# Transformer forward pass with three attention mixers and modulated feed-forward blocks

A Trainium2 kernel in Tile, and a series of changes to it. Each change is traced through the code, then its result is given.

The kernel keeps the activations as eight [128, 512] tiles `X` and passes them through `mixer_a`, `ffn_a`, `mixer_sb`, `mixer_dsa` and two runs of `ffn_conv`, with each large matmul done as three passes over hi and lo float32r halves. PSUM is shared out by tag: three "mm" banks, two "sc", one "po" and one two-bank "tt" tile. The modulation columns `self.mod`, `self.A` and `self.bsh` are produced by the generator `ada_steps`, which each `next` in `self.step` advances, mostly by one reduction and one load through a single "ada" buffer, between the feed-forward slabs. `attend` interleaves the score blocks of the next head pair, the value product of the current pair and a `filler` of projections, and `queue` chains its matmuls in code order. Dependencies between tiles and slots order nearly everything else, so a value must be written in the code before the line that reads it.

## The inputs

The reference program's inputs, by name, type and shape:

~~~text
x: float32 [1, 512, 1024]
p: float32 [1, 1, 512, 256]
ln_pre_mix: float32 [1, 1024]
w_in: float32 [1, 1024, 2560]
sgu_ln_g: float32 [1, 128]
sgu_ln_b: float32 [1, 128]
w_spatial: float32 [1, 4, 128, 128]
b_spatial: float32 [1, 4, 128]
attn_out_norm: float32 [1, 512]
sgu_out_norm: float32 [1, 512]
w_out: float32 [1, 1024, 1024]
ln_post_mix: float32 [1, 1024]
ln_pre_ffn: float32 [1, 1024]
w_gate_up: float32 [1, 1024, 5632]
w_down: float32 [1, 2816, 1024]
ln_post_ffn: float32 [1, 1024]
w_pe_gate: float32 [1, 1024, 1024]
b_pe_gate: float32 [1, 1024]
w_pe_proj: float32 [1, 256, 1024]
c_2: float32 [1, 1024]
ada_w_2: float32 [2, 1024, 6144]
ada_b_2: float32 [2, 6144]
norm_mix_2: float32 [2, 1024]
norm_ffn_2: float32 [2, 1024]
sb_w_in_2: float32 [1, 1024, 3072]
sb_w_out_2: float32 [1, 1024, 1024]
dsa_w_in_2: float32 [1, 1024, 2760]
dsa_q_norm_2: float32 [1, 128]
dsa_k_norm_2: float32 [1, 128]
dsa_w_uv_2: float32 [1, 16, 128, 64]
dsa_w_out_2: float32 [1, 1024, 1024]
rel_bias_2: float32 [32, 16]
ffn_w_up_2: float32 [2, 1024, 5632]
ffn_conv_w_2: float32 [2, 3, 5632]
ffn_conv_b_2: float32 [2, 5632]
ffn_w_down_2: float32 [2, 2816, 1024]
~~~

## The kernel

This version passes the check below. Parts that the changes do not touch are left out, as marked.

~~~python
import math
from contextlib import ExitStack
import concourse.bass as bass
import concourse.tile as tile
from concourse import mybir
F32 = mybir.dt.float32
F32R = mybir.dt.float32r
BF16 = mybir.dt.bfloat16
AF = mybir.ActivationFunctionType
ALU = mybir.AluOpType
PSUM = bass.MemoryType.PSUM
P = 128
S = 512
NB = S // P
D = 1024
KD = D // P
DFF = 2816
KF = DFF // P
EPS = 1e-6
NEG = -1e30
SENT = -3.0e38
TOPK = 128
AH, SBH, DH, IH = 8, 16, 16, 8
UNIT = 1024
BANKS = {"mm": 3, "sc": 2, "po": 1}
COLS = {}
# ... lines 27 to 36 left out
NCOLS = _n
def t5_buckets():
    out = []
    for n in range(S):
        if n < 16:
            out.append(n)
        else:
            v = 16 + int(math.log(n / 16) / math.log(128 / 16) * 16)
            out.append(min(v, 31))
    return out
class K:
    def __init__(self, tc, a, stop=99):
        self.tc, self.nc, self.a, self.stop = tc, tc.nc, a, stop
        self.n = 0
        self.turn = 0
        self.last = None
    def t(self, pool, shape, dt=F32, tag="t", bufs=None):
        self.n += 1
        return pool.tile(list(shape), dt, name=f"{tag}_{self.n}", tag=tag, bufs=bufs)
    def order(self, on):
        self.last = [] if on else None
    def queue(self, ins):
        if self.last is not None:
            for before in self.last:
                self.tc.add_manual_dep(ins.ins, before.ins.name,
                                       mybir.DependencyInfo(mybir.DependencyClass.NoSync, mybir.DependencyReason.DATA),
                                       reason="issue order")
            self.last = [ins]
    def matmul(self, *args, **kw):
        self.queue(self.nc.tensor.matmul(*args, **kw))
    def transpose(self, *args):
        self.queue(self.nc.tensor.transpose(*args))
    def unit(self, src, widths=(512, 512), eng=None):
        nc = self.nc
        n = sum(widths)
        raw = self.t(self.wp, [P, UNIT], F32, "raw", bufs=4)
        nc.sync.dma_start(raw[:, :n], src[:, :n])
        out, c = [], 0
        for w in widths:
            hi = self.t(self.wp, [P, 512], F32R, "whi", bufs=7)
            lo = self.t(self.wp, [P, 512], F32R, "wlo", bufs=7)
            nc.scalar.copy(hi[:, :w], raw[:, c:c + w])
            (eng or nc.vector).tensor_sub(lo[:, :w], raw[:, c:c + w], hi[:, :w].bitcast(F32))
            out.append((hi, lo))
            c += w
        return out
    def mm3(self, out, wh, wl, xh, xl, start, stop):
        mm = self.matmul
        mm(out, wl, xh, start=start, stop=False)
        mm(out, wh, xh, start=False, stop=False)
        mm(out, wh, xl, start=False, stop=stop)
# ... lines 88 to 102 left out
    def slabs(self, pss, parts, xs, m=P, per=4, ks=None, n=None):
        for _ in self.slab_steps(pss, parts, xs, m, per, ks, n):
            pass
# ... lines 106 to 117 left out
    def tokmajor(self, pss, srcs, xs):
        for _ in self.tok_steps(pss, srcs, xs):
            pass
# ... lines 121 to 132 left out
    def bank(self, tag):
        return self.t(self.pp, [P, S], F32, tag, bufs=BANKS[tag])
    def any_ps(self):
        self.turn = (self.turn + 1) % 5
        return self.bank("sc" if self.turn > 2 else "mm")
    def mm_ps(self):
        return self.bank("mm")
    def sc_ps(self):
        return self.bank("sc")
    def tr_ps(self):
        return self.t(self.pp, [P, 2, S], F32, "tt", bufs=1)[:, 0, :]
    def four(self):
        return [self.bank("mm"), self.bank("mm"), self.bank("mm"), self.bank("po")]
    def add_square(self, acc, src, pool=None, tag="acc", eng=None):
        if acc is None:
            return self.square(src, self.t(pool or self.sp, [P, S], F32, tag, bufs=1))
        (eng or self.nc.gpsimd).tensor_add(acc, acc, self.square(src))
        return acc
    def square(self, src, out=None):
        sq = self.t(self.sp, [P, S], F32, "sq", bufs=2) if out is None else out
        self.nc.scalar.activation(sq, src, AF.Square)
        return sq
    def rsqrt(self, x, tag="rc", bufs=3, scale=1.0, pool=None):
        nc = self.nc
        n = x.shape[-1]
# ... lines 158 to 170 left out
    def stats(self, src, ones, out=None):
        rc = self.norm_cols(src, ones)
        return rc, self.norm_rows(rc, out)
    def norm_cols(self, src, ones):
        nc = self.nc
        pc = self.tr_ps()
        for tb in range(NB):
            self.matmul(pc[:, tb:tb + 1], src[:, tb * P:(tb + 1) * P], ones[:, 0:1], start=True, stop=True)
        ms = self.t(self.sp, [P, NB], F32, "ms", bufs=2)
        nc.vector.tensor_scalar(ms, pc[:, :NB], EPS, None, op0=ALU.add)
        rc = self.t(self.sp, [P, NB], F32, "rc", bufs=3)
        nc.gpsimd.tensor_tensor(rc, ms, self.mhalf[:, :NB], op=ALU.pow)
        return rc
    def norm_rows(self, rc, out=None):
# ... lines 185 to 191 left out
        if out == "bc":
            R = self.t(self.cp, [P, D], F32, "bc", bufs=1)[:, :S]
        else:
            R = self.t(self.sp, [P, S], F32, "R", bufs=1) if out is None else out
        nc.vector.tensor_copy(R, pb)
        return R
    def split(self, src, i, kind="h", pool=None):
        pool = pool or self.xp
        hi = self.t(pool, [P, S], F32R, f"{kind}h{i}", bufs=1)
        lo = self.t(pool, [P, S], F32R, f"{kind}l{i}", bufs=1)
        self.nc.scalar.copy(hi, src)
        self.nc.vector.tensor_sub(lo, src, hi.bitcast(F32))
        return hi, lo
    def split_scaled(self, src, col, i, kind="h", pool=None):
        pool = pool or self.xp
        tags = (f"hl{2 * i}", f"hl{2 * i + 1}") if kind == "hl" else (f"{kind}h{i}", f"{kind}l{i}")
        hi, lo = (self.t(pool, [P, S], F32R, tag, bufs=1) for tag in tags)
        self.nc.scalar.activation(hi, src, AF.Copy, scale=col)
        self.nc.vector.scalar_tensor_tensor(lo, src, col, hi.bitcast(F32), op0=ALU.mult, op1=ALU.subtract)
        return hi, lo
    def col(self, name, i=0):
        c = COLS[name] + i
        return self.consts[:, c:c + 1]
    def build(self):
        tc, nc, a = self.tc, self.nc, self.a
        with ExitStack() as ctx:
            cp = ctx.enter_context(tc.tile_pool(name="const", bufs=1))
            self.wp = ctx.enter_context(tc.tile_pool(name="w", bufs=1))
            self.xp = ctx.enter_context(tc.tile_pool(name="x", bufs=1))
            self.sp = ctx.enter_context(tc.tile_pool(name="small", bufs=1))
            self.dp = ctx.enter_context(tc.tile_pool(name="dram", bufs=1, space=bass.MemoryType.DRAM))
            self.pp = ctx.enter_context(tc.tile_pool(name="banks", bufs=1, space=PSUM))
            self.cp = cp
            X = [self.t(self.xp, [P, S], F32, f"X{k}") for k in range(KD)]
# ... lines 226 to 245 left out
            self.c_row = self.dp.tile([1, D], F32, name="c_row", tag="c_row")
# ... lines 247 to 251 left out
            X, M, R = self.mixer_a(X)
# ... lines 253 to 270 left out
    def dump(self, X):
        for k in range(KD):
            self.nc.sync.dma_start(self.a["out"][:, k], X[k])
    def mixer_a(self, X):
        tc, nc, a = self.tc, self.nc, self.a
        xs = []
        def take(k):
            if k:
                nc.sync.dma_start(X[k], a["x"][:, k])
            xs.append(self.split_scaled(X[k], self.col("ln_pre_mix", k), k))
            return xs[k]
        with ExitStack() as ctx:
            mp = ctx.enter_context(tc.tile_pool(name="mixa", bufs=1))
            gctx = ctx.enter_context(ExitStack())
            pm2 = gctx.enter_context(tc.tile_pool(name="gate", bufs=1))
# ... lines 286 to 294 left out
            V = []
# ... lines 296 to 326 left out
            RB = self.t(pm2, [P, 4, P], F32, "RB")
# ... lines 328 to 353 left out
            at = ctx.enter_context(tc.tile_pool(name="atta", bufs=1))
# ... lines 355 to 357 left out
            def project(i, j):
                ps = self.mm_ps()
                yield from self.slab_steps([ps], [self.unit(w0[12 + 2 * i + j])], xs)
                if j == 0:
                    self.stack_q(qs[i % 2], ps, -0.125, R0)
                else:
                    ks[i] = self.stack_k(at, ps, R0)
            bias = {}
            def block(h, qb):
# ... lines 367 to 369 left out
                L = (qb + 1) * P
# ... lines 371 to 376 left out
                return self.softmax(at, sb, nm, L, -1.0)
            def av(i, A):
                o, tr, mul = self.av(at, A, lambda kb, h: V[kb][:, (2 * i + h) * 64:(2 * i + h + 1) * 64], nc.scalar.copy)
                def end():
                    if i < 2:
                        ms[i] = self.split_scaled(o, self.col("attn_out_norm", i), i, "m", mp)
                    else:
                        ms[i] = self.split_scaled(o, self.col("attn_out_norm", i), i, "hl")
                    aacc[0] = self.add_square(aacc[0], o)
                return tr, mul, end
            M, macc = [], None
            def filler():
                for j in (1, 0):
                    yield from project(1, j)
                    yield
                rc = self.norm_cols(sacc, self.ones512)
                for i in (2, 3):
                    for j in (1, 0):
                        yield from project(i, j)
                        if i == 2 and j == 1:
                            Rs = self.norm_rows(rc, self.t(mp, [P, S], F32, "sacc", bufs=1))
                        yield
                for n in range(8):
                    ps = self.mm_ps()
                    yield from self.slab_steps([ps], [self.unit(a["w_out"][n][:, 512:], (512,))], ms[4:])
                    m = self.t(self.xp, [P, S], F32, f"hh{n}", bufs=1)
                    nc.vector.tensor_mul(m, ps, Rs)
                    M.append(m)
                    yield
# ... lines 406 to 431 left out
        _, R = self.stats(macc, self.ones1k, out="bc")
        return X, M, R
    def attend(self, pairs, block, av, filler, budget, ahead=0):
        A = None
        self.order(True)
        for _ in range(ahead):
            next(filler, None)
        for i in range(-1, pairs):
            nxt, n = [[], []], budget[i + 1]
            if i >= 0:
                tr, mul, end = av(i, A)
            for s in range(8):
                if i + 1 < pairs:
                    nxt[s // NB].append(block(2 * i + 2 + s // NB, s % NB))
                if i >= 0 and s % 2:
                    tr(s // 2)
                    if s > 1:
                        mul(s // 2 - 1)
                for _ in range((s + 1) * n // 8 - s * n // 8):
                    next(filler, None)
            if i >= 0:
                mul(NB - 1)
                end()
            A = nxt
        for _ in filler:
            pass
        self.order(False)
    def stack_q(self, out, src, scale, R=None):
        nc = self.nc
        if R is not None:
            f = self.t(self.sp, [P, S], F32, "sq", bufs=2)
            nc.vector.scalar_tensor_tensor(f, src, scale, R, op0=ALU.mult, op1=ALU.mult)
            src, scale = f, 1.0
        for h in range(2):
            hs, other = slice(h * 64, h * 64 + 64), slice(64 - h * 64, 128 - h * 64)
            nc.scalar.activation(out[hs, h, :], src[hs], AF.Copy, scale=scale)
            nc.vector.scalar_tensor_tensor(out[other, h, :], src[hs], scale, out[hs, h, :].bitcast(F32),
                                           op0=ALU.mult, op1=ALU.subtract)
    def stack_k(self, pool, src, R=None):
# ... lines 471 to 481 left out
        return k
    def stacked(self, ps, q, k, h, qb, stop=True):
        n = max((qb + 1) * P, 256)
        for j in (1, 0):
            self.matmul(ps[:, :n], q[:, h, qb * P:(qb + 1) * P], k[:, h % k.shape[1], j, :n], start=j == 1, stop=stop and j == 0)
    def post(self, X, M, R, k):
        self.nc.vector.tensor_mul(M[k], M[k], R)
        self.nc.vector.tensor_add(X[k], X[k], M[k])
    def dilated_bias(self, pool, keep):
# ... lines 491 to 505 left out
        t2 = self.t(pool, [P, S], F32, "lt2")
        nc.vector.tensor_scalar(base, cnt, 0.0, 1e30, op0=ALU.is_equal, op1=ALU.mult)
        for c in (2, 3):
            nc.vector.tensor_scalar(t2, cnt, float(c), -math.log(c), op0=ALU.is_equal, op1=ALU.mult)
            nc.vector.tensor_add(base, base, t2)
        nc.gpsimd.affine_select(base, base, pattern=[[-1, S]], compare_op=ALU.is_ge, fill=1e30,
                                base=S - P, channel_multiplier=1)
        return dist, base
    def softmax(self, pool, sb, nm, L, sign):
        nc = self.nc
        e = self.t(pool, [P, L], F32, f"A{L}", bufs=4)
        den = self.t(pool, [P, 1], F32, "den", bufs=3)
        nc.scalar.activation(e, sb[:, :L], AF.Exp, bias=nm, scale=sign, accum_out=den)
        rd = self.t(pool, [P, 1], F32, "rd", bufs=2)
        nc.vector.reciprocal(rd, den)
        nc.vector.tensor_scalar(e, e, rd, None, op0=ALU.mult)
        return e
    def av(self, pool, A, V, copy):
        nc = self.nc
        out, at = self.bank("po"), {}
        def tr(kb):
            n = S - kb * P
            pt = self.t(self.pp, [P, 2, S], F32, "tt", bufs=1)
            for h in range(2):
                for qb in range(kb, NB):
                    self.transpose(pt[:, h, (qb - kb) * P:(qb - kb + 1) * P], A[h][qb][:, kb * P:(kb + 1) * P], self.ident)
            at[kb] = self.t(pool, [P, 2, S], F32, "AT", bufs=2)
            if copy is None:
                nc.vector.tensor_copy(at[kb][:, 0, :n], pt[:, 0, :n])
                nc.scalar.copy(at[kb][:, 1, :n], pt[:, 1, :n])
            else:
                copy(at[kb][:, :, :n], pt[:, :, :n])
        def mul(kb):
            for h in range(2):
                self.matmul(out[h * 64:h * 64 + 64, kb * P:], V(kb, h), at[kb][:, h, :S - kb * P], start=kb == 0, stop=kb == NB - 1)
        return out, tr, mul
    def ffn_a(self, X, M, R):
        tc, nc, a = self.tc, self.nc, self.a
        acc, xs = None, []
        with tc.tile_pool(name="ffn", bufs=1) as fp:
# ... lines 546 to 553 left out
            _, R = self.stats(acc, self.ones1k)
            self.ada = self.ada_steps(0)
            hs = []
            for n in range(KF):
                if n > 1:
                    for j in range(2):
                        ps.append(self.any_ps())
                        self.slabs(ps[-1:], [self.unit(a["w_gate_up"][2 * n + j])], xs)
                        self.step()
                pg, pu = ps[:2]
                ps = ps[2:]
# ... lines 565 to 572 left out
            for k in range(2):
                e = self.t(self.sp, [P, S], F32, "sq", bufs=2)
                nc.scalar.dma_start(e, a["p"][:, k])
                hi = self.t(fp, [P, S], F32R, "g", bufs=2)
                lo = self.t(fp, [P, S], F32R, "u", bufs=2)
                nc.scalar.copy(hi, e)
                nc.vector.tensor_sub(lo, e, hi.bitcast(F32))
                es.append((hi, lo))
            M, macc = [], None
            for n in range(8):
                ps = self.down(a["w_down"][n], hs)
                macc = self.add_square(macc, ps, eng=nc.vector if n == 7 else None)
                M.append(self.t(self.xp, [P, S], F32, f"hh{n}", bufs=1))
                nc.scalar.mul(M[n], ps, self.col("ln_post_ffn", n))
                self.step(2)
            _, R = self.stats(macc, self.ones1k, out="psum")
            E = []
            for n in range(8):
                if n % 4 == 0:
                    w = self.unit(a["w_pe_proj"][n // 4], (512, 512))
                ps = self.bank("sc" if n % 2 else "mm")
                hi, lo = w[n % 4 // 2]
                c = n % 2 * 256
                self.slabs([ps], [[(hi[:, c:], lo[:, c:])]], es)
                e = self.t(fp, [P, S], F32, f"Hh{n}", bufs=1)
                nc.scalar.copy(e, ps)
                E.append(e)
            ps = self.four()
# ... lines 601 to 608 left out
            for n in range(8):
                if n == 0:
                    self.slabs(ps, w, xs)
                elif n > 3:
                    ps = [self.mm_ps()]
                    self.slabs(ps, [self.unit(a["w_pe_gate"][n])], xs)
                g = self.t(fp, [P, S], F32, "g", bufs=2)
# ... lines 616 to 618 left out
                self.finish(X, n, 0)
                self.step()
    def down(self, src, hs):
        ps = self.any_ps()
        w = self.unit(src[:, :1024]) + self.unit(src[:, 1024:2048]) + self.unit(src[:, 2048:], (512, 256))
        self.slabs([ps], [w], hs)
        return ps
    def broadcast_row(self, src):
        cb = self.t(self.cp, [P, D], F32, "bc", bufs=1)
        self.nc.sync.dma_start(cb, src)
        return cb
    def step(self, n=1):
        for _ in range(n):
            next(self.ada, None)
    def dots(self, jobs):
        nc, raw = self.nc, None
        for i, (src, row, out) in enumerate(jobs):
            raw = self.t(self.wp, [P, D], F32, "ada", bufs=1)
            nc.sync.dma_start(raw, src)
            yield
            self.tc.keep_in_program_order(
                nc.vector.tensor_tensor_reduce(raw, raw, row, scale=1.0, scalar=0.0, op0=ALU.mult, op1=ALU.add, accum_out=out))
    def ada_steps(self, l):
        nc, a = self.nc, self.a
        cb = self.broadcast_row(bass.AP(tensor=self.c_row.tensor, offset=self.c_row.offset, ap=[[0, P], [1, D]]))
        mod = self.mod[l]
        yield from self.dots([(a["ada_w"][l, f], cb, mod[:, f:f + 1]) for f in range(48)])
        c = COLS[f"ada_b{l}"]
        nc.vector.tensor_add(mod, mod, self.consts[:, c:c + 48])
        for j, norm in enumerate(("norm_mix", "norm_ffn")):
            c = COLS[f"{norm}{l}"]
            nc.vector.scalar_tensor_tensor(self.A[2 * l + j], mod[:, 24 * j + 8:24 * j + 16], 1.0, self.consts[:, c:c + KD],
                                           op0=ALU.add, op1=ALU.mult)
        pt = self.tr_ps()
        self.transpose(pt[:48, :P], mod, self.ident)
        rows = self.t(self.sp, [P, S], F32, "sq", bufs=2)[:48, :P]
        nc.scalar.copy(rows, pt[:48, :P])
        flat = self.dp.tile([48, P], F32, name=f"mods{l}", tag=f"mods{l}")
        nc.sync.dma_start(flat, rows)
        for j in range(2):
            b = 2 * l + j
            sh = self.broadcast_row(bass.AP(tensor=flat.tensor, offset=flat.offset + 24 * j * P, ap=[[0, P], [1, D]]))
            yield from self.dots([(a["w_first"][b, i], sh, self.bsh[b][:, i:i + 1]) for i in range(4)])
    def begin(self):
        self.acc, self.xd = None, []
    def finish(self, X, n, b):
        self.xd.append(self.split_scaled(X[n], self.A[b][:, n:n + 1], n))
        self.acc = self.add_square(self.acc, X[n])
    def residual(self, X, n, ps, l, gate, b):
        self.nc.vector.scalar_tensor_tensor(X[n], ps, self.mod[l][:, gate * 8 + n:gate * 8 + n + 1], X[n],
                                            op0=ALU.mult, op1=ALU.add)
        if b < 4:
            self.finish(X, n, b)
        else:
            self.nc.sync.dma_start(self.a["out"][:, n], X[n])
    def enter(self, X, b, ws):
        nc = self.nc
        pss = [self.bank("mm"), self.bank("mm"), self.bank("sc"), self.bank("po")]
        w = self.units(ws)
        self.slabs(pss, w, self.xd, ks=range(0, 2))
        rc = self.norm_cols(self.acc, self.ones1k)
        self.slabs(pss, w, self.xd, ks=range(2, 4))
        R = self.norm_rows(rc)
        self.slabs(pss, w, self.xd, ks=range(4, KD))
        def slab(i, out=None, raw=False):
            u = self.t(self.sp, [P, S], F32, "sq", bufs=2) if out is None else out
            nc.vector.tensor_mul(u, pss[i], R)
            if raw:
                return u, self.bsh[b][:, i:i + 1]
            nc.scalar.activation(u, u, AF.Identity, bias=self.bsh[b][:, i:i + 1])
            return u
        mod, sh = self.mod[b // 2], 24 * (b % 2)
        def operand(pool, tag):
            xs = []
            for k in range(KD):
                hi = self.t(self.xp, [P, S], F32R, f"hh{k}", bufs=1)
                lo = self.t(self.xp, [P, S], F32R, f"hl{k}", bufs=1)
                f = self.t(pool, [P, S], F32, tag(k), bufs=1)
                (nc.gpsimd if k % 4 else nc.vector).tensor_mul(f, X[k], R)
                nc.vector.tensor_scalar(f, f, self.A[b][:, k:k + 1], mod[:, sh + k:sh + k + 1], op0=ALU.mult, op1=ALU.add)
                nc.scalar.copy(hi, f)
                nc.vector.tensor_sub(lo, f, hi.bitcast(F32))
                xs.append((hi, lo))
            return xs
        return slab, operand
    def project(self, X, src, ms, l, gate, b):
        state = {}
        def start(k):
            if not state:
                state.update(ps=[self.mm_ps() for _ in range(3)], w=self.units([src[i] for i in range(3)]), k=0)
            for j in range(state["k"], k):
                yield from self.slab_steps(state["ps"], state["w"], ms, ks=[j], n=KD)
                yield
            state["k"] = k
        def fourth(k):
            state["ps"].append(self.sc_ps())
            state["w"].append(self.unit(src[3]))
            yield from self.slab_steps(state["ps"][3:], state["w"][3:], ms, ks=range(k), n=KD)
            yield
        def rest():
            self.begin()
            ps, w = state["ps"], state["w"]
            self.slabs(ps, w, ms, ks=range(state["k"], KD))
            for n in range(KD):
                if not ps:
                    ps = [self.mm_ps()]
                    self.slabs(ps, [self.unit(src[n])], ms)
                self.residual(X, n, ps.pop(0), l, gate, b)
        return start, fourth, rest
    def mixer_sb(self, X):
        tc, nc, a = self.tc, self.nc, self.a
        with tc.tile_pool(name="sb", bufs=1) as mp:
            w = a["sb_w_in"]
            slab, operand = self.enter(X, 0, [w[8 + i] for i in range(4)])
            identb = self.t(mp, [P, P], BF16, "identb")
            nc.vector.tensor_copy(identb, self.ident)
            dmask = self.t(mp, [P, S], F32, "keep", bufs=2)[:, :P]
            nc.vector.memset(dmask, 0.0)
            nc.gpsimd.affine_select(dmask, dmask, pattern=[[-1, P]], compare_op=ALU.is_gt, fill=NEG, base=0, channel_multiplier=1)
            dmaskb = self.t(mp, [P, P], BF16, "dmaskb")
            nc.vector.tensor_copy(dmaskb, dmask)
            zero = self.t(mp, [P, 1], F32, "zero")
            nc.vector.memset(zero, 0.0)
            V = [self.t(mp, [P, 1024], F32, f"v{tb}") for tb in range(NB)]
            qs, ks = [self.t(mp, [P, 2, S], F32R, f"qs{b}") for b in range(2)], {}
            def take(i, j, src):
                if j == 0:
                    self.stack_q(qs[i % 2], src, 0.125)
                else:
                    ks[i] = self.stack_k(mp, src)
            xs = operand(mp, lambda k: f"mh{k}" if k < 6 else f"ml{k - 6}")
            for i in range(2):
                for j in range(2):
                    take(i, j, slab(2 * i + j))
            def values(half, pv):
                yield from self.tok_steps(pv, [w[4 * half + i] for i in range(4)], xs)
                for tb in range(NB):
                    nc.scalar.copy(V[tb][:, half * 512:(half + 1) * 512], pv[tb])
            ms = []
            def block(h, qb):
                L = (qb + 1) * P
                ps = self.sc_ps()
                self.stacked(ps, qs[h // 2 % 2], ks[h // 2], h % 2, qb, False)
                self.matmul(ps[:, L - P:L], identb, dmaskb, start=False, stop=True)
                keep = self.t(mp, [P, S], F32, "keep", bufs=2)
                nc.scalar.activation(keep[:, :L], ps[:, :L], AF.Sigmoid, scale=-1.0)
                beta = self.t(mp, [P, L], F32, f"A{L}", bufs=4)
                nc.scalar.activation(beta, ps[:, :L], AF.Sigmoid)
                nc.vector.tensor_tensor_scan(keep[:, :L][:, ::-1], keep[:, :L][:, ::-1], zero.to_broadcast([P, L]), 1.0,
                                             op0=ALU.mult, op1=ALU.add)
                nc.gpsimd.tensor_mul(beta[:, :L - 1], beta[:, :L - 1], keep[:, 1:L])
                return beta
            def av(i, A):
                o, tr, mul = self.av(mp, A, lambda kb, h: V[kb][:, (2 * i + h) * 64:(2 * i + h + 1) * 64], None if i == 7 else nc.vector.tensor_copy)
                def end():
                    if i < 6:
                        ms.append(self.split(o, i, "m", mp))
                        return
                    m = self.t(mp, [P, 2, 2, S], F32R, "k", bufs=2)
                    nc.scalar.copy(m[:, 0, 0, :], o)
                    nc.vector.tensor_sub(m[:, 0, 1, :], o, m[:, 0, 0, :].bitcast(F32))
                    ms.append((m[:, 0, 0, :], m[:, 0, 1, :]))
                return tr, mul, end
            def filler():
                tt = self.t(self.pp, [P, 2, S], F32, "tt", bufs=1)
                yield from values(1, [tt[:, 0, :], tt[:, 1, :], self.bank("po"), self.mm_ps()])
                yield
                for i in range(2, 8):
                    for j in (1, 0):
                        pq = self.mm_ps()
                        yield from self.slab_steps([pq], [self.unit(w[8 + 2 * i + j])], xs)
                        take(i, j, pq)
                        yield
                yield from start(KD - 1)
                yield from fourth(KD - 1)
            for _ in values(0, [self.mm_ps(), self.mm_ps(), self.mm_ps(), self.sc_ps()]):
                pass
            start, fourth, rest = self.project(X, a["sb_w_out"], ms, 0, 2, 1)
            self.attend(SBH // 2, block, av, filler(), (38, 16, 16, 16, 16, 16, 10, 12, 16))
            rest()
    def ffn_conv(self, X, l):
        tc, nc, a = self.tc, self.nc, self.a
        with tc.tile_pool(name="ffn", bufs=1) as fp:
            w = a["ffn_w_up"][l]
            cc = self.t(fp, [P, 4, 44], F32, "conv")
            nc.sync.dma_start(cc, a["conv"][l])
            slab, operand = self.enter(X, 2 * l + 1, [w[i] for i in range(4)])
            xs = operand(fp, lambda k: f"Hh{14 + k}")
            if l == 0:
                self.ada = self.ada_steps(1)
            hs = []
            for n in range(KF):
                ys = []
                for j in range(2):
                    if n < 2:
                        ps = slab(2 * n + j)
                    else:
                        ps = self.any_ps()
                        self.slabs([ps], [self.unit(w[2 * n + j])], xs)
                        self.step(1 + j * (n % 2))
                    f = j * KF + n
                    y = self.t(fp, [P, S], F32, "gu"[j], bufs=2)
                    tap = [cc[:, t, f:f + 1] for t in range(3)]
                    nc.scalar.activation(y, ps, AF.Identity, bias=cc[:, 3, f:f + 1], scale=tap[2])
                    for d in (1, 2):
                        nc.vector.scalar_tensor_tensor(y[:, d:], ps[:, :S - d], tap[2 - d], y[:, d:], op0=ALU.mult, op1=ALU.add)
                    ys.append(y)
                g, u = ys
                nc.scalar.activation(g, g, AF.Silu)
                nc.gpsimd.tensor_mul(g, g, u)
                hs.append(self.split(g, n, "H", fp))
            self.begin()
            for n in range(8):
                ps = self.down(a["ffn_w_down"][l, n], hs)
                self.step()
                self.residual(X, n, ps, l, 5, 2 * l + 2)
    def mixer_dsa(self, X):
        tc, nc, a = self.tc, self.nc, self.a
        with ExitStack() as ctx:
            Tw = self.Tw
            mp = ctx.enter_context(tc.tile_pool(name="dsa", bufs=1))
            w = a["dsa_w_in"]
            slab, operand = self.enter(X, 2, [w[i] for i in range(4)])
            xs = operand(mp, lambda k: f"q{8 + k}")
            lat = slab(0, self.t(mp, [P, S], F32, "q13"))
            def index_query(i, u, bias):
                q = self.t(mp, [P, 2, S], F32R, f"v{i}")
                for h in range(2):
                    hs, other = slice(h * 64, h * 64 + 64), slice(64 - h * 64, 128 - h * 64)
                    nc.scalar.activation(q[hs, h, :], u[hs], AF.Identity, bias=bias[hs])
                    nc.vector.scalar_tensor_tensor(q[other, h, :], u[hs], bias[hs], q[hs, h, :].bitcast(F32),
                                                   op0=ALU.add, op1=ALU.subtract)
                return q
            qi = [index_query(i, *slab(1 + i, raw=True)) for i in range(3)]
            pq = self.mm_ps()
            self.slabs([pq], [self.unit(w[4])], xs)
            q = self.t(mp, [P, 2, S], F32R, "v3")
            self.stack_q(q, pq, 1.0)
            qi.append(q)
            pk = self.mm_ps()
            self.slabs([pk[:72]], [self.unit(w[5], (288, 288))], xs, m=72)
            ki = self.t(mp, [P, 1, 2, S], F32R, "AT", bufs=2)
            for h in range(2):
                hs = slice(h * 64, h * 64 + 64)
                nc.scalar.copy(ki[hs, 0, 0, :], pk[0:64])
                if h == 0:
                    nc.vector.tensor_sub(ki[hs, 0, 1, :], pk[0:64], ki[hs, 0, 0, :].bitcast(F32))
                else:
                    nc.scalar.copy(ki[hs, 0, 1, :], ki[0:64, 0, 1, :].bitcast(F32))
            wiT = self.t(mp, [P, S], F32, "Th", bufs=2)[:IH]
            nc.scalar.mul(wiT, pk[64:72], IH ** -0.5)
# ... lines 870 to 875 left out
            for qb in range(1, NB):
                L = (qb + 1) * P
                isc = self.t(mp, [P, L], F32, f"isc{qb}")
                for h in range(IH):
                    ps = self.sc_ps()
                    self.stacked(ps, qi[h // 2], ki, h % 2, qb)
                    r = self.t(mp, [P, S], F32, "sb", bufs=2)
                    nc.scalar.activation(r[:, :L], ps[:, :L], AF.Relu)
                    if h == 0:
                        nc.vector.tensor_scalar(isc[:, :L], r[:, :L], wi[:, qb, 0:1], None, op0=ALU.mult)
                    else:
                        nc.vector.scalar_tensor_tensor(isc[:, :L], r[:, :L], wi[:, qb, h:h + 1], isc[:, :L],
                                                       op0=ALU.mult, op1=ALU.add)
                nc.gpsimd.affine_select(isc[:, L - P:L], isc[:, L - P:L], pattern=[[-1, P]], compare_op=ALU.is_ge,
                                        fill=NEG, base=0, channel_multiplier=1)
                work[qb] = isc
            def rounds(n):
                for _ in range(n):
                    for qb in range(1, NB):
                        L = (qb + 1) * P
                        m8 = self.t(mp, [P, 8], F32, "m8", bufs=8)
                        nc.vector.max(m8, work[qb][:, :L])
                        nc.vector.match_replace(work[qb][:, :L], m8, work[qb][:, :L], SENT)
            ones32 = self.t(mp, [P, 32], F32, "ones32")
            nc.vector.memset(ones32, 1.0 / DH / 8)
            Q, rq = [], []
            def query(h, n):
                pq = self.mm_ps()
                yield from self.slab_steps([pq], [self.unit(w[6 + h], eng=nc.gpsimd)], xs)
                q = self.t(mp, [P, S], F32, f"q{h}")
                nc.scalar.copy(q, pq)
                Q.append(q)
                rounds(n)
            def norms(h):
                rows = self.t(self.sp, [P, S], F32, "R", bufs=1)
                for j in range(4):
                    sq = self.square(Q[h - 3 + j])
                    yield
                    pn, js = self.sc_ps(), slice(j * 32, (j + 1) * 32)
                    self.matmul(pn[js], ones32, sq, start=True, stop=True)
                    nc.scalar.copy(rows[js], pn[js])
                yield
                yield
                pt = self.sc_ps()
                for qb in range(NB):
                    self.transpose(pt[:, qb * P:(qb + 1) * P], rows[:, qb * P:(qb + 1) * P], self.ident)
                ms_ = self.t(mp, [P, NB, 4], F32, "qms", bufs=2)
                nc.vector.tensor_scalar(ms_, pt.rearrange("p (b j r) -> p b j r", b=NB, j=4)[:, :, :, 0], EPS, None, op0=ALU.add)
                r_ = self.rsqrt(ms_.rearrange("p b j -> p (b j)"), f"rq{h // 4}", 1, 128.0 ** -0.5, mp)
                rq.append(r_.rearrange("p (b j) -> p b j", b=NB))
            for h in range(4):
                for _ in query(h, 2):
                    pass
            for _ in norms(3):
                pass
            Rk = self.t(mp, [P, S], F32, "bm", bufs=2)
            self.stats(self.square(lat), self.ones128, out=Rk)
            gg = self.t(mp, [P, 1], F32, "gg")
            nc.vector.tensor_mul(gg, self.col("dsa_q_norm"), self.col("dsa_k_norm"))
            kn = self.t(mp, [P, S], F32, "kn")
            nc.vector.scalar_tensor_tensor(kn, lat, gg, Rk, op0=ALU.mult, op1=ALU.mult)
            lh = self.t(mp, [P, S], F32R, "q14")
            ll = self.t(mp, [P, S], F32R, "q15")
            nc.scalar.copy(lh, lat)
            nc.vector.tensor_sub(ll, lat, lh.bitcast(F32))
            wu = self.unit(a["dsa_w_uv"])
            V = [self.t(mp, [P, 1024], F32, f"v{tb}") for tb in range(NB)]
            for half in range(2):
                for tb in range(NB):
                    ts = slice(tb * P, (tb + 1) * P)
                    ps = self.mm_ps()
                    self.mm3(ps, lh[:, ts], ll[:, ts], wu[half][0], wu[half][1], True, True)
                    nc.scalar.copy(V[tb][:, half * 512:(half + 1) * 512], ps)
            for h in range(4, 8):
                for _ in query(h, 2):
                    pass
            for _ in norms(7):
                pass
            pick = [None] * NB
            for qb in range(NB):
                L = (qb + 1) * P
                if qb == 0:
                    pk_ = self.t(mp, [P, L], F32, "pick0")
                    nc.vector.memset(pk_, 0.0)
                else:
                    pk_ = work[qb]
                    nc.vector.tensor_scalar(pk_[:, :L], work[qb][:, :L], SENT, NEG, op0=ALU.not_equal, op1=ALU.mult)
                nc.gpsimd.affine_select(pk_[:, L - P:L], pk_[:, L - P:L], pattern=[[-1, P]], compare_op=ALU.is_ge,
                                        fill=NEG, base=0, channel_multiplier=1)
                pick[qb] = pk_
            ms = []
            Ts = {}
            def block(h, qb):
# ... lines 969 to 971 left out
                L = (qb + 1) * P
                ps = self.sc_ps()
                self.matmul(ps[:, :L], Q[h][:, qb * P:(qb + 1) * P], kn[:, :L], start=True, stop=True)
                bm = self.t(mp, [P, S], F32, "bm", bufs=2)
                nc.gpsimd.tensor_add(bm[:, :L], Ts[h][:, :L][:, ::-1], pick[qb][:, :L])
                sb = self.t(mp, [P, S], F32, "sb", bufs=2)
                nc.vector.scalar_tensor_tensor(sb[:, :L], ps[:, :L], rq[h // 4][:, qb, h % 4:h % 4 + 1], bm[:, :L],
                                               op0=ALU.mult, op1=ALU.add)
                nm = self.t(mp, [P, 1], F32, "nm", bufs=4)
                nc.vector.tensor_reduce(nm, sb[:, :L], axis=mybir.AxisListType.X, op=ALU.max, negate=True)
                return self.softmax(mp, sb, nm, L, 1.0)
            def av(i, A):
                o, tr, mul = self.av(mp, A, lambda kb, h: V[kb][:, (2 * i + h) * 64:(2 * i + h + 1) * 64], nc.scalar.copy)
                def end():
                    hi = self.t(mp, [P, S], F32R, f"q{2 * i}")
                    lo = self.t(mp, [P, S], F32R, f"q{2 * i + 1}")
                    nc.scalar.copy(hi, o)
                    nc.vector.tensor_sub(lo, o, hi.bitcast(F32))
                    ms.append((hi, lo))
                return tr, mul, end
            def filler():
                norm = iter(())
                for h in range(8, 16):
                    for _ in query(h, 0):
                        yield
                        next(norm, None)
                    yield
                    if h in (11, 15):
                        norm = norms(h)
                for _ in start(KD - 1):
                    yield
                    next(norm, None)
                yield from fourth(KD - 1)
            start, fourth, rest = self.project(X, a["dsa_w_out"], ms, 1, 2, 3)
            self.attend(DH // 2, block, av, filler(), (14, 12, 12, 10, 12, 12, 5, 5, 12))
            rest()
    def rel_bias(self, pool):
        nc, a = self.nc, self.a
        rb = self.t(self.cp, [DH, 32], F32, "rb")
        nc.gpsimd.dma_start(rb, a["rel_bias"])
        row = self.t(pool, [P, 2, S], F32, "AT", bufs=2).rearrange("p a b -> p (a b)")[:DH]
        b = t5_buckets()
        runs = []
        for x in range(1024):
            v = b[min(max(x - P + 1, 0), S - 1)]
            if runs and runs[-1][0] == v:
                runs[-1][2] = x + 1
            else:
                runs.append([v, x, x + 1])
        for v, x0, x1 in runs:
            nc.gpsimd.tensor_copy(row[:, x0:x1], rb[:, v:v + 1].to_broadcast([DH, x1 - x0]))
        self.Tw = self.dp.tile([DH, 1024], F32, name="Tw", tag="Tw")
        nc.gpsimd.dma_start(self.Tw, row)
def lay_out(i):
    import numpy as np
    def c(x):
        return np.ascontiguousarray(x)
    def fm(w):
        k, n = w.shape
        return c(w.reshape(k // P, P, n // P, P).transpose(2, 1, 0, 3).reshape(n // P, P, k))
    def tm(w):
        m = w.shape[1] // 512
        return c(w.reshape(4, 2, P, m, 512).transpose(3, 0, 2, 1, 4).reshape(4 * m, P, 1024))
    def pairs(a, b):
        return c(np.stack([fm(a), fm(b)], 1).reshape(-1, P, a.shape[0]))
    def cols(v):
        return v.reshape(-1, P).T
# ... lines 1039 to 1069 left out
    for l in range(2):
        if l == 0:
            first += [sb[:, x:x + P] for x in (0, 1024, P, 1024 + P)]
        else:
            first += [ds[:, 2048 + x:2048 + x + P] for x in (0, P, 2 * P, 3 * P)]
        first += [up[l][:, x:x + P] for x in (0, DFF, P, DFF + P)]
# ... lines 1076 to 1082 left out
    o["conv"] = c(np.concatenate([i["ffn_conv_w_2"], i["ffn_conv_b_2"][:, None]], 1).reshape(2, 4, 44, P).transpose(0, 3, 1, 2))
    o["consts"] = c(np.concatenate([cols(parts[n] if n in parts else i[n]) for n in COLS], 1))
    return o
def kernel(_stop=99, **inputs):
# ... lines 1087 to 1091 left out
    for name, v in lay_out(inputs).items():
        arrays[f"in_{name}"] = v
        args[name] = nc.dram_tensor(f"in_{name}", v.shape, mybir.dt.from_np(v.dtype), kind="ExternalInput").ap()
    args["out"] = nc.dram_tensor("out_x", (P, KD, S), F32, kind="ExternalOutput").ap()
# ... lines 1096 to 1101 left out
~~~

## The check

Each version is built for the chip and then run in the instruction-level simulator with its race detector on. The run must end, and the outputs must be finite and agree with the reference within bounds. A version can fail by a data race (a PSUM bank conflict among them), a semaphore race, a deadlock, NaN or inf, wrong values, a read of memory that it has not written, or a refusal by the build. The simulator fills memory that was never written with NaN and refuses most reads of bytes that still belong to an earlier tile. Tile gives a tile its slot at its first write; tiles of one tag take their slots in the order in which the code first writes them, while other ready work may be reordered; a deadlock over slots is found when the kernel is built.

## Change 1, to the kernel above

~~~diff
--- before.py
+++ after.py
@@ -649,6 +649,8 @@
             c = COLS[f"{norm}{l}"]
             nc.vector.scalar_tensor_tensor(self.A[2 * l + j], mod[:, 24 * j + 8:24 * j + 16], 1.0, self.consts[:, c:c + KD],
                                            op0=ALU.add, op1=ALU.mult)
+        for _ in range(3):
+            yield
         pt = self.tr_ps()
         self.transpose(pt[:48, :P], mod, self.ident)
         rows = self.t(self.sp, [P, S], F32, "sq", bufs=2)[:48, :P]
@@ -815,7 +817,7 @@
                     else:
                         ps = self.any_ps()
                         self.slabs([ps], [self.unit(w[2 * n + j])], xs)
-                        self.step(1 + j * (n % 2))
+                        self.step()
                     f = j * KF + n
                     y = self.t(fp, [P, S], F32, "gu"[j], bufs=2)
                     tap = [cc[:, t, f:f + 1] for t in range(3)]
@@ -823,6 +825,8 @@
                     for d in (1, 2):
                         nc.vector.scalar_tensor_tensor(y[:, d:], ps[:, :S - d], tap[2 - d], y[:, d:], op0=ALU.mult, op1=ALU.add)
                     ys.append(y)
+                    if n >= KF // 2 and j == 0:
+                        self.step()
                 g, u = ys
                 nc.scalar.activation(g, g, AF.Silu)
                 nc.gpsimd.tensor_mul(g, g, u)
@@ -830,7 +834,7 @@
             self.begin()
             for n in range(8):
                 ps = self.down(a["ffn_w_down"][l, n], hs)
-                self.step()
+                self.step(2)
                 self.residual(X, n, ps, l, 5, 2 * l + 2)
     def mixer_dsa(self, X):
         tc, nc, a = self.tc, self.nc, self.a
@@ -946,8 +950,8 @@
                     ps = self.mm_ps()
                     self.mm3(ps, lh[:, ts], ll[:, ts], wu[half][0], wu[half][1], True, True)
                     nc.scalar.copy(V[tb][:, half * 512:(half + 1) * 512], ps)
-            for h in range(4, 8):
-                for _ in query(h, 2):
+            for h in range(4, 9):
+                for _ in query(h, 2 if h < 8 else 0):
                     pass
             for _ in norms(7):
                 pass
@@ -991,7 +995,7 @@
                 return tr, mul, end
             def filler():
                 norm = iter(())
-                for h in range(8, 16):
+                for h in range(9, 16):
                     for _ in query(h, 0):
                         yield
                         next(norm, None)
@@ -1003,7 +1007,7 @@
                     next(norm, None)
                 yield from fourth(KD - 1)
             start, fourth, rest = self.project(X, a["dsa_w_out"], ms, 1, 2, 3)
-            self.attend(DH // 2, block, av, filler(), (14, 12, 12, 10, 12, 12, 5, 5, 12))
+            self.attend(DH // 2, block, av, filler(), (10, 10, 10, 11, 11, 12, 5, 5, 12))
             rest()
     def rel_bias(self, pool):
         nc, a = self.nc, self.a
~~~

The change adds three bare yields to `ada_steps`, redistributes the `self.step` calls in `ffn_conv`, moves `query(8, 0)` ahead of `attend` in `mixer_dsa`, and lowers the first `attend` budgets. Two things are to be checked: whether `self.A[2]` is written before `finish` in `ffn_conv` first reads it, and whether `Q` and `rq` hold each head's entry before `block` reads it.

`dots` loads `raw`, yields, and reduces it on the following call, so the 48 `ada_w` jobs end on call 49, which also writes `self.A[2]`. In `ffn_conv`, n = 2 to 21 gives 40 steps, and `if n >= KF // 2 and j == 0:` adds 11. `self.step(2)` precedes `self.residual`, so `finish` first reads after 53 calls. Three bare yields and eight more jobs end the generator at call 60, and 51 + 16 = 67; for layer 0 the printed steps of `ffn_a` give 40 + 16 + 8 = 64.

Heads 0 to 8 enter `Q` before `attend` and `filler` goes on at 9, so index equals head; `norms(7)` reads `Q[4]` to `Q[7]`. Let a query take q calls of `filler`. `norms` appends to `rq` on its seventh `next`. In the kernel above `rq[3]` comes at call 8q + 8, and `block(12, 0)` indexes it after 72 calls, so q ≤ 8.

Here it comes at call 7q + 8 ≤ 64, and 10 + 10 + 10 + 11 + 11 + 12 = 64. `rq[2]` comes at call 32 for q = 8 and sooner for smaller q; `block(8, 0)` follows call 41. Every index exists when read. `start` begins q calls sooner, at call 7q + 1. `ms[0]` to `ms[2]` come six, eight and seven calls sooner and the rest eight, which covers q ≤ 6; at q = 7 or 8 `start` begins at call 50 or 57, after `ms[2]` at 41.

Verdict: it passes the check.

Result: the version passed the check.

## Change 2, to the kernel above

~~~diff
--- before.py
+++ after.py
@@ -636,8 +636,7 @@
             raw = self.t(self.wp, [P, D], F32, "ada", bufs=1)
             nc.sync.dma_start(raw, src)
             yield
-            self.tc.keep_in_program_order(
-                nc.vector.tensor_tensor_reduce(raw, raw, row, scale=1.0, scalar=0.0, op0=ALU.mult, op1=ALU.add, accum_out=out))
+            nc.vector.tensor_tensor_reduce(raw, raw, row, scale=1.0, scalar=0.0, op0=ALU.mult, op1=ALU.add, accum_out=out)
     def ada_steps(self, l):
         nc, a = self.nc, self.a
         cb = self.broadcast_row(bass.AP(tensor=self.c_row.tensor, offset=self.c_row.offset, ap=[[0, P], [1, D]]))
@@ -724,6 +723,7 @@
                     ps = [self.mm_ps()]
                     self.slabs(ps, [self.unit(src[n])], ms)
                 self.residual(X, n, ps.pop(0), l, gate, b)
+                self.step()
         return start, fourth, rest
     def mixer_sb(self, X):
         tc, nc, a = self.tc, self.nc, self.a
@@ -795,6 +795,8 @@
                 pass
             start, fourth, rest = self.project(X, a["sb_w_out"], ms, 0, 2, 1)
             self.attend(SBH // 2, block, av, filler(), (38, 16, 16, 16, 16, 16, 10, 12, 16))
+            self.step(100)
+            self.ada = self.ada_steps(1)
             rest()
     def ffn_conv(self, X, l):
         tc, nc, a = self.tc, self.nc, self.a
@@ -804,8 +806,6 @@
             nc.sync.dma_start(cc, a["conv"][l])
             slab, operand = self.enter(X, 2 * l + 1, [w[i] for i in range(4)])
             xs = operand(fp, lambda k: f"Hh{14 + k}")
-            if l == 0:
-                self.ada = self.ada_steps(1)
             hs = []
             for n in range(KF):
                 ys = []
@@ -815,7 +815,7 @@
                     else:
                         ps = self.any_ps()
                         self.slabs([ps], [self.unit(w[2 * n + j])], xs)
-                        self.step(1 + j * (n % 2))
+                        self.step()
                     f = j * KF + n
                     y = self.t(fp, [P, S], F32, "gu"[j], bufs=2)
                     tap = [cc[:, t, f:f + 1] for t in range(3)]
@@ -907,16 +907,16 @@
                 Q.append(q)
                 rounds(n)
             def norms(h):
-                rows = self.t(self.sp, [P, S], F32, "R", bufs=1)
+                pn = self.mm_ps()
                 for j in range(4):
                     sq = self.square(Q[h - 3 + j])
                     yield
-                    pn, js = self.sc_ps(), slice(j * 32, (j + 1) * 32)
-                    self.matmul(pn[js], ones32, sq, start=True, stop=True)
-                    nc.scalar.copy(rows[js], pn[js])
+                    self.matmul(pn[j * 32:(j + 1) * 32, :], ones32, sq, start=True, stop=True)
+                rows = self.t(self.sp, [P, S], F32, "sq", bufs=2)
+                nc.scalar.copy(rows, pn)
                 yield
                 yield
-                pt = self.sc_ps()
+                pt = self.mm_ps()
                 for qb in range(NB):
                     self.transpose(pt[:, qb * P:(qb + 1) * P], rows[:, qb * P:(qb + 1) * P], self.ident)
                 ms_ = self.t(mp, [P, NB, 4], F32, "qms", bufs=2)
~~~

The change drops `keep_in_program_order`, starts `ada_steps(1)` before `rest` in `mixer_sb`, steps it there, and has `norms` gather its four sums in one "mm" bank. Two things are to be checked: whether `self.A[2]` is written before `finish` reads it, and whether `pn` and `pt` can get "mm" slots alongside the banks that `start` holds.

`rest` in `mixer_sb` now steps `ada_steps(1)` eight times, `ffn_conv` adds 20 × 2 = 40, and one step precedes the first `residual`. Reducing each of 48 jobs one call after its load puts the `self.A[2]` write on call 49. 8 + 40 + 1 = 49, and `finish` reads afterwards.

`start` takes three `mm_ps` tiles that accumulate until `rest` hands them to `residual`, and `BANKS` gives "mm" three slots. `filler` advances `norms(15)` once per yield of `start`. `pn` lives from its first `ones32` matmul until `nc.scalar.copy(rows, pn)` after the fourth. That makes four tiles for three slots.

If a bank of `start` is first written after `pn`, it waits on `pn` and the other two. `queue` chains the matmuls of `attend`, so this one blocks the remaining `ones32` matmuls that must run before `pn` is copied out. If all three banks come first, `pn` waits for `rest`, which needs `ms[7]`, hence heads 14 and 15, hence `rq[3]` from `norms(15)` itself. Both orders close the circle.

Verdict: it deadlocks.

Result: the version deadlocked.

~~~text
DeadlockException: Deadlock detected!
Tile raw_3448_14016 (needed by I-14017, InstDMACopy from kernel.py::73) is waiting for a slot of tag 'raw' of pool 'w' (bufs=4); all of that tag's slots are held by raw_3395_13778, raw_3421_13887, raw_3430_13930, raw_3439_13973.
Tile Th_3287_13491 (needed by I-13492, InstDMACopy from kernel.py::971) is waiting for a slot of tag 'Th' of pool 'dsa' (bufs=2); all of that tag's slots are held by Th_3209_13272, Th_3254_13405.
Tile whi_3398_13784 (needed by I-13786, InstTensorCopy from kernel.py::78) is waiting for a slot of tag 'whi' of pool 'w' (bufs=7); all of that tag's slots are held by whi_3195_13239, whi_3197_13243, whi_3199_13247, whi_3201_13251, whi_3203_13255, whi_3205_13259, whi_3396_13780.
[cut]
~~~

## Change 3, to the kernel above

~~~diff
--- before.py
+++ after.py
@@ -636,8 +636,7 @@
             raw = self.t(self.wp, [P, D], F32, "ada", bufs=1)
             nc.sync.dma_start(raw, src)
             yield
-            self.tc.keep_in_program_order(
-                nc.vector.tensor_tensor_reduce(raw, raw, row, scale=1.0, scalar=0.0, op0=ALU.mult, op1=ALU.add, accum_out=out))
+            nc.vector.tensor_tensor_reduce(raw, raw, row, scale=1.0, scalar=0.0, op0=ALU.mult, op1=ALU.add, accum_out=out)
     def ada_steps(self, l):
         nc, a = self.nc, self.a
         cb = self.broadcast_row(bass.AP(tensor=self.c_row.tensor, offset=self.c_row.offset, ap=[[0, P], [1, D]]))
@@ -724,6 +723,7 @@
                     ps = [self.mm_ps()]
                     self.slabs(ps, [self.unit(src[n])], ms)
                 self.residual(X, n, ps.pop(0), l, gate, b)
+                self.step()
         return start, fourth, rest
     def mixer_sb(self, X):
         tc, nc, a = self.tc, self.nc, self.a
@@ -795,6 +795,8 @@
                 pass
             start, fourth, rest = self.project(X, a["sb_w_out"], ms, 0, 2, 1)
             self.attend(SBH // 2, block, av, filler(), (38, 16, 16, 16, 16, 16, 10, 12, 16))
+            self.step(100)
+            self.ada = self.ada_steps(1)
             rest()
     def ffn_conv(self, X, l):
         tc, nc, a = self.tc, self.nc, self.a
@@ -804,8 +806,6 @@
             nc.sync.dma_start(cc, a["conv"][l])
             slab, operand = self.enter(X, 2 * l + 1, [w[i] for i in range(4)])
             xs = operand(fp, lambda k: f"Hh{14 + k}")
-            if l == 0:
-                self.ada = self.ada_steps(1)
             hs = []
             for n in range(KF):
                 ys = []
@@ -815,7 +815,7 @@
                     else:
                         ps = self.any_ps()
                         self.slabs([ps], [self.unit(w[2 * n + j])], xs)
-                        self.step(1 + j * (n % 2))
+                        self.step()
                     f = j * KF + n
                     y = self.t(fp, [P, S], F32, "gu"[j], bufs=2)
                     tap = [cc[:, t, f:f + 1] for t in range(3)]
@@ -830,7 +830,7 @@
             self.begin()
             for n in range(8):
                 ps = self.down(a["ffn_w_down"][l, n], hs)
-                self.step()
+                self.step(2)
                 self.residual(X, n, ps, l, 5, 2 * l + 2)
     def mixer_dsa(self, X):
         tc, nc, a = self.tc, self.nc, self.a
~~~

The change drops `keep_in_program_order` from `dots`, starts `ada_steps(1)` before `rest` in `mixer_sb`, steps it in `rest`, and alters the step counts in `ffn_conv`. Two things are to be checked: whether each `raw` is reduced before the "ada" slot is refilled, and whether `self.A[2]` is written before `finish` in `ffn_conv` first reads it.

Each job in `dots` makes a new tile of tag "ada", which has one slot. After the `yield`, `tensor_tensor_reduce` on `raw` is traced first, and only then does the loop make the next `raw` and its `dma_start`. A tile's slot comes free when all its accessors are done, here the load and the reduction. The reduction needs only that load and `row`, so the refill waits for it and nothing waits in a ring, with or without `keep_in_program_order`.

In `ffn_a` the printed steps give `ada_steps(0)` 40 + 16 + 8 = 64 calls, and it ends at 57, so `self.step(100)` finds it exhausted. The new `ada_steps(1)` gets eight calls in `rest`, and `ffn_conv` no longer replaces it. The slabs for n = 2 to 21 add 40, and `self.step(2)` makes 50 before the first `self.residual`.

`self.A[2]` is written on call 49, ahead of `finish`. The down loop ends at 48 + 16 = 64 calls, past call 57, which reduces the last column of `self.bsh[3]`.

Verdict: it passes the check.

Result: the version passed the check.

## Change 4, to the kernel above

~~~diff
--- before.py
+++ after.py
@@ -815,7 +815,7 @@
                     else:
                         ps = self.any_ps()
                         self.slabs([ps], [self.unit(w[2 * n + j])], xs)
-                        self.step(1 + j * (n % 2))
+                        self.step(0 if n < 5 else 1 + j)
                     f = j * KF + n
                     y = self.t(fp, [P, S], F32, "gu"[j], bufs=2)
                     tap = [cc[:, t, f:f + 1] for t in range(3)]
@@ -830,7 +830,7 @@
             self.begin()
             for n in range(8):
                 ps = self.down(a["ffn_w_down"][l, n], hs)
-                self.step()
+                self.step(2)
                 self.residual(X, n, ps, l, 5, 2 * l + 2)
     def mixer_dsa(self, X):
         tc, nc, a = self.tc, self.nc, self.a
~~~

The change makes `ffn_conv` take no steps while `n < 5`, then `1 + j` steps per slab, and two steps per down-projection. Two things are to be checked: whether `self.A[2]` is written before `finish` first reads it in the down loop, and whether `self.bsh[2]` and `self.bsh[3]` are complete before `slab` reads them.

`dots` reduces a job one call after loading it, so the 48 `ada_w` jobs end on call 49 of `ada_steps(1)`, and that call writes `self.A[2]`. In `ffn_conv` with `l == 0`, n = 2 to 4 make no call. The 17 values n = 5 to 21 make 1 + 2 each, 51 together. `self.step(2)` stands before `self.residual`, so `finish` first reads `self.A[2][:, 0:1]` after 53 calls, four past the write.

Call 49 also transposes `mod` and loads the first `w_first` job. Calls 50 to 53 reduce the four columns of `self.bsh[2]`, and calls 54 to 57 those of `self.bsh[3]`, where the generator ends. The down loop runs from call 52 to call 67: it finishes `self.bsh[2]` at n = 0 and `self.bsh[3]` at n = 2.

`slab` in `mixer_dsa` reads `self.bsh[2]` after that loop, and `slab` in the second `ffn_conv` reads `self.bsh[3]` later still. The remaining steps call `next(self.ada, None)` on an exhausted generator and do nothing.

Verdict: it passes the check.

Result: the version passed the check.

## Change 5, on top of change 4

~~~diff
--- before.py
+++ after.py
@@ -649,6 +649,8 @@
             c = COLS[f"{norm}{l}"]
             nc.vector.scalar_tensor_tensor(self.A[2 * l + j], mod[:, 24 * j + 8:24 * j + 16], 1.0, self.consts[:, c:c + KD],
                                            op0=ALU.add, op1=ALU.mult)
+        for _ in range(3):
+            yield
         pt = self.tr_ps()
         self.transpose(pt[:48, :P], mod, self.ident)
         rows = self.t(self.sp, [P, S], F32, "sq", bufs=2)[:48, :P]
@@ -795,6 +797,8 @@
                 pass
             start, fourth, rest = self.project(X, a["sb_w_out"], ms, 0, 2, 1)
             self.attend(SBH // 2, block, av, filler(), (38, 16, 16, 16, 16, 16, 10, 12, 16))
+            self.step(100)
+            self.ada = self.ada_steps(1)
             rest()
     def ffn_conv(self, X, l):
         tc, nc, a = self.tc, self.nc, self.a
~~~

The change adds three bare yields to `ada_steps`, and in `mixer_sb` runs `self.step(100)` and assigns a new `ada_steps(1)` before `rest`. Two things are to be checked: whether the generator that `ffn_conv` replaces has left no work that a reader needs, and whether the lengthened `ada_steps` writes `self.A` and `self.bsh` before each is read.

Calling `self.ada_steps(1)` only makes a generator; its body starts at the first `next`. After the assignment in `mixer_sb` comes `rest()`, which contains no `self.step`, and then `ffn_conv` with `l == 0` assigns another. The replaced one has made no tile, no load and no write. The generator that `self.step(100)` drives is `ada_steps(0)`. It now needs 60 calls, and the printed steps of `ffn_a` give 40 + 16 + 8 = 64, with 56 of them before `self.finish(X, n, 0)` first reads `self.A[0]`, written on call 49.

In `ada_steps(1)` the 48 jobs end on call 49, which writes `self.A[2]` before the first bare yield. The slabs for n = 5 to 21 give 17 × 3 = 51 calls, and `self.step(2)` makes 53 before the first `residual`.

Calls 49 to 51 end in the bare yields and call 52 loads the first `w_first` job. Calls 53 to 56 complete `self.bsh[2]`, and 57 to 60 complete `self.bsh[3]`. The down loop reaches call 67, so both are whole before `mixer_dsa` begins.

Verdict: it passes the check.

Result: the version passed the check.

## Change 6, to the kernel above

~~~diff
--- before.py
+++ after.py
@@ -724,6 +724,7 @@
                     ps = [self.mm_ps()]
                     self.slabs(ps, [self.unit(src[n])], ms)
                 self.residual(X, n, ps.pop(0), l, gate, b)
+                self.step()
         return start, fourth, rest
     def mixer_sb(self, X):
         tc, nc, a = self.tc, self.nc, self.a
@@ -815,7 +816,7 @@
                     else:
                         ps = self.any_ps()
                         self.slabs([ps], [self.unit(w[2 * n + j])], xs)
-                        self.step(1 + j * (n % 2))
+                        self.step()
                     f = j * KF + n
                     y = self.t(fp, [P, S], F32, "gu"[j], bufs=2)
                     tap = [cc[:, t, f:f + 1] for t in range(3)]
@@ -823,6 +824,8 @@
                     for d in (1, 2):
                         nc.vector.scalar_tensor_tensor(y[:, d:], ps[:, :S - d], tap[2 - d], y[:, d:], op0=ALU.mult, op1=ALU.add)
                     ys.append(y)
+                    if n >= KF // 2 and j == 0:
+                        self.step()
                 g, u = ys
                 nc.scalar.activation(g, g, AF.Silu)
                 nc.gpsimd.tensor_mul(g, g, u)
@@ -946,8 +949,8 @@
                     ps = self.mm_ps()
                     self.mm3(ps, lh[:, ts], ll[:, ts], wu[half][0], wu[half][1], True, True)
                     nc.scalar.copy(V[tb][:, half * 512:(half + 1) * 512], ps)
-            for h in range(4, 8):
-                for _ in query(h, 2):
+            for h in range(4, 9):
+                for _ in query(h, 2 if h < 8 else 0):
                     pass
             for _ in norms(7):
                 pass
~~~

The change steps `self.ada` in `rest`, redistributes the steps in `ffn_conv`, and extends the loop of queries before `norms(7)` in `mixer_dsa` to head 8. Two things are to be checked: whether `Q` holds each head once and at its own index when `norms` and `block` read it, and whether `self.A[2]` is written before `finish` reads it.

The loop ahead of `norms(7)` now runs `query(8, 0)`, and `filler` still begins with `for h in range(8, 16):`. Head 8 is therefore queried twice: `Q[8]` and `Q[9]` are both tiles of tag "q8", which has one slot in pool "dsa".

The second `nc.scalar.copy(q, pq)` into "q8" waits until `Q[8]` is released, and its last reader is the matmul of `block(8, 3)`. `block(8, 0)` indexes `rq[2]`, which `norms(11)` appends, so `norms(11)` is traced earlier. Its j = 1 squares `Q[9]`, the waiting tile, for the `ones32` matmul. `queue` chains every matmul inside `attend`, so the matmuls of `block(8, qb)` stand behind that one. The copy waits for the block, the block for the norm, and the norm for the copy: a deadlock when the kernel is built.

The shifted indices from `Q[9]` on are a second fault that would give wrong values, but the build ends first. `self.A[2]` holds: 40 + 11 + 1 = 52 calls precede `finish`, and call 49 writes it.

Verdict: it deadlocks.

Result: the version deadlocked.

~~~text
DeadlockException: Deadlock detected!
Tile q8_2810_12215 (needed by I-12216, InstTensorCopy from kernel.py::909) is waiting for a slot of tag 'q8' of pool 'dsa' (bufs=1); all of that tag's slots are held by q8_2751_12044.
Tile raw_3414_13840 (needed by I-13841, InstDMACopy from kernel.py::73) is waiting for a slot of tag 'raw' of pool 'w' (bufs=4); all of that tag's slots are held by raw_3147_13128, raw_3208_13289, raw_3209_13291, raw_3210_13293.
Tile whi_3150_13134 (needed by I-13136, InstTensorCopy from kernel.py::78) is waiting for a slot of tag 'whi' of pool 'w' (bufs=7); all of that tag's slots are held by whi_2966_12631, whi_2968_12635, whi_3039_12831, whi_3041_12835, whi_3099_12990, whi_3101_12994, whi_3148_13130.
[cut]
~~~

## Change 7, on top of change 5

~~~diff
--- before.py
+++ after.py
@@ -726,6 +726,7 @@
                     ps = [self.mm_ps()]
                     self.slabs(ps, [self.unit(src[n])], ms)
                 self.residual(X, n, ps.pop(0), l, gate, b)
+                self.step()
         return start, fourth, rest
     def mixer_sb(self, X):
         tc, nc, a = self.tc, self.nc, self.a
@@ -797,8 +798,6 @@
                 pass
             start, fourth, rest = self.project(X, a["sb_w_out"], ms, 0, 2, 1)
             self.attend(SBH // 2, block, av, filler(), (38, 16, 16, 16, 16, 16, 10, 12, 16))
-            self.step(100)
-            self.ada = self.ada_steps(1)
             rest()
     def ffn_conv(self, X, l):
         tc, nc, a = self.tc, self.nc, self.a
~~~

The change adds `self.step()` after each `residual` in `rest` and removes the `self.step(100)` and the assignment of `ada_steps(1)` from `mixer_sb`. Two things are to be checked: whether `ada_steps(0)` has written `self.A`, `self.mod` and `self.bsh` before their readers, and whether `ada_steps(1)`, begun in `ffn_conv`, writes `self.A[2]` before `finish` reads it.

`ffn_a` steps `ada_steps(0)` in printed lines 20 × 2 = 40 times in the slab loop, 8 × 2 = 16 in the down loop and 8 in the gate loop. Call 49 completes `self.mod[0]` and writes `self.A[0]` and `self.A[1]`; `self.finish(X, n, 0)` first reads after 56. With three bare yields and eight `w_first` jobs the generator ends at call 60, and 64 calls cover it. `self.bsh[0]` and `self.bsh[1]` are whole before `mixer_sb` is entered. The eight new steps in its `rest` reach an exhausted generator, where `next(self.ada, None)` returns None.

`ffn_conv` with `l == 0` assigns `ada_steps(1)` ahead of its loop. The 17 values n = 5 to 21 step 1 + 2 times each, giving 51. `self.step(2)` makes 53 before the first `self.residual`, and call 49 has written `self.A[2]`.

The down loop brings the total to 67. Call 56 completes `self.bsh[2]` and call 60 completes `self.bsh[3]`, both before `mixer_dsa`, so the steps in its `rest` also do nothing.

Verdict: it passes the check.

Result: the version passed the check.

## Change 8, on top of change 5

~~~diff
--- before.py
+++ after.py
@@ -726,6 +726,7 @@
                     ps = [self.mm_ps()]
                     self.slabs(ps, [self.unit(src[n])], ms)
                 self.residual(X, n, ps.pop(0), l, gate, b)
+                self.step()
         return start, fourth, rest
     def mixer_sb(self, X):
         tc, nc, a = self.tc, self.nc, self.a
@@ -808,8 +809,6 @@
             nc.sync.dma_start(cc, a["conv"][l])
             slab, operand = self.enter(X, 2 * l + 1, [w[i] for i in range(4)])
             xs = operand(fp, lambda k: f"Hh{14 + k}")
-            if l == 0:
-                self.ada = self.ada_steps(1)
             hs = []
             for n in range(KF):
                 ys = []
@@ -819,7 +818,7 @@
                     else:
                         ps = self.any_ps()
                         self.slabs([ps], [self.unit(w[2 * n + j])], xs)
-                        self.step(0 if n < 5 else 1 + j)
+                        self.step()
                     f = j * KF + n
                     y = self.t(fp, [P, S], F32, "gu"[j], bufs=2)
                     tap = [cc[:, t, f:f + 1] for t in range(3)]
@@ -834,7 +833,7 @@
             self.begin()
             for n in range(8):
                 ps = self.down(a["ffn_w_down"][l, n], hs)
-                self.step(2)
+                self.step()
                 self.residual(X, n, ps, l, 5, 2 * l + 2)
     def mixer_dsa(self, X):
         tc, nc, a = self.tc, self.nc, self.a
~~~

The change steps `self.ada` in `rest`, removes the assignment of `ada_steps(1)` from `ffn_conv`, and reduces the steps there to one per slab and one per down-projection. Two things are to be checked: whether `self.bsh[2]` and `self.bsh[3]` are complete before `slab` reads them, and whether `self.A[2]` is written before `finish` in `ffn_conv` first reads it.

`mixer_sb` assigns `ada_steps(1)` before `rest`, which now steps it KD = 8 times. `ffn_conv` with `l == 0` keeps that generator and adds 20 × 2 = 40 slab steps and 8 down steps, 56 in all. Call 49 ends the 48 `ada_w` jobs, calls 49 to 51 stop at the bare yields, and call 52 loads the first `w_first` job. Calls 53 to 56 reduce the four columns of `self.bsh[2]`, so the last down step, at n = 7, completes it before `slab` in `mixer_dsa` reads it.

Calls 57 to 60 reduce `self.bsh[3]`. `rest` in `mixer_dsa` supplies them at n = 0 to 3, and the second `ffn_conv` calls `slab` only after `mixer_dsa` has returned. In between, the "ada" and "bc" slots stay with this generator; no printed line of `mixer_dsa` asks for either tag.

`self.A[2]` is written on call 49. The count before the first `self.residual` in the down loop is 8 + 40 + 1 = 49, and `self.step()` stands on the line above it, so the write is traced before `finish` reads.

Verdict: it passes the check.

Result: the version passed the check.

## Change 9, on top of change 3

~~~diff
--- before.py
+++ after.py
@@ -806,6 +806,8 @@
             nc.sync.dma_start(cc, a["conv"][l])
             slab, operand = self.enter(X, 2 * l + 1, [w[i] for i in range(4)])
             xs = operand(fp, lambda k: f"Hh{14 + k}")
+            if l == 0:
+                self.ada = self.ada_steps(1)
             hs = []
             for n in range(KF):
                 ys = []
@@ -830,7 +832,7 @@
             self.begin()
             for n in range(8):
                 ps = self.down(a["ffn_w_down"][l, n], hs)
-                self.step(2)
+                self.step()
                 self.residual(X, n, ps, l, 5, 2 * l + 2)
     def mixer_dsa(self, X):
         tc, nc, a = self.tc, self.nc, self.a
~~~

The change assigns a new `ada_steps(1)` in `ffn_conv` when `l == 0`, after `rest` has stepped the earlier one, and reduces the down loop to one step each. Two things are to be checked: whether the "ada" and "bc" slots can pass from the replaced generator to the new one, and whether `self.A[2]` is written before `finish` first reads it.

`rest` in `mixer_sb` advances the first `ada_steps(1)` eight times: eight loads of `raw` and seven reductions. When `ffn_conv` replaces the generator, the eighth `raw` has its load as its only accessor, and `cb` has its load and seven reductions. Slots come free when the accessors are done, and none of these waits for a later line. The "ada" and "bc" slots pass to the new generator.

The new `ada_steps(1)` starts again at column 0. It reduces a job one call after loading it, so `self.A[2]` is written on call 49. The slabs for n = 2 to 21 step once each, 20 × 2 = 40 calls, and the down loop steps once before the first `self.residual`, making 41.

That call reduces column 39. `residual` has b = 2, and `finish` passes `self.A[2][:, 0:1]` as the scale in `split_scaled`. The eight calls of the discarded generator do not count, and the loop ends at call 48. No line has written `self.A[2]`, so the activation reads memory that nothing filled.

Verdict: it reads memory that it has not written, or goes out of bounds.

Result: the version read memory that it had not written, or went out of bounds.

~~~text
RuntimeError: Attempt to read data for sbuf tensor A2_21_107 (id: 26) accessed memory that's uninitialized
~~~
